# A change to a kernel

A Trainium2 kernel in raw Bass. Each change is traced through the code before it is run; then its result is given, and at the end why.

## The inputs

From the reference program:

~~~python
D_MODEL = 1024
BATCH = 1
SEQ = 1024
DEPTH = 2
DEC_BATCH = 8
DEC_SEQ = 4
PAST_LEN = 256
PAGE_SIZE = 128
N_A_LAYERS = DEPTH // 2
N_B_LAYERS = DEPTH - N_A_LAYERS
D_RNN = D_MODEL
N_LRU_BLOCKS = 8
LRU_BLOCK = D_RNN // N_LRU_BLOCKS
LRU_C = 8.0
CONV_A_WIDTH = 4
N_HEADS = 16
HEAD_DIM = D_MODEL // N_HEADS
D_FF = 3 * D_MODEL
CONV_F_WIDTH = 3
Q_BLOCK = 128
FORGET_BIAS_OFFSET = 3.0
RMS_EPS = 1e-6
kernel_name = "yoco_hawk_fox_convffn_step"
~~~

The reference program's inputs, by name, type and shape:

~~~text
x_prompt: float32 [1, 1024, 1024]
x_sample: float32 [8, 4, 1024]
cache_k: float32 [20, 128, 16, 64]
cache_v: float32 [20, 128, 16, 64]
cache_logf: float32 [20, 128, 16]
state_lru_h: float32 [1, 8, 1024]
state_lru_conv: float32 [1, 8, 3, 1024]
state_ffn_conv: float32 [2, 8, 2, 3072]
page_table: int32 [8, 2]
norm_a_g: float32 [1, 1024]
w_a_in: float32 [1, 1024, 2048]
conv_a_w: float32 [1, 4, 1024]
conv_a_b: float32 [1, 1024]
w_a_gate: float32 [1, 8, 128, 256]
b_a_gate: float32 [1, 8, 256]
lru_lambda: float32 [1, 1024]
w_a_out: float32 [1, 1024, 1024]
norm_f_g: float32 [2, 1024]
w_f_in: float32 [2, 1024, 6144]
conv_f_w: float32 [2, 3, 3072]
conv_f_b: float32 [2, 3072]
w_f_out: float32 [2, 3072, 1024]
norm_kv_g: float32 [1024]
w_kv: float32 [1024, 2064]
b_forget: float32 [16]
norm_b_g: float32 [1, 1024]
w_q: float32 [1, 1024, 1024]
w_o: float32 [1, 1024, 1024]
norm_out_g: float32 [1024]
~~~

## The kernel

This version passes the check below. Parts that the changes do not touch are left out, as marked.

~~~python
from contextlib import ExitStack
import numpy as np
import concourse.bass as bass
from concourse import mybir
F32 = mybir.dt.float32
F32R = mybir.dt.float32r
BF16 = mybir.dt.bfloat16
I32 = mybir.dt.int32
ALU = mybir.AluOpType
ACT = mybir.ActivationFunctionType
P = 128
D = 1024
KT = D // P
SEQ = 1024
DB, DS = 8, 4
NS = DB * DS
T = SEQ + NS
CH = T // 3
TAIL = SEQ - 2 * CH
NH, HD = 16, 64
NHP = NH // 2
# ... lines 22 to 25 left out
FSTEPS = DF // P // FT
FJ = 2 * FT + KT
NQB = SEQ // P
WA, WF = 4, 3
EPS = 1e-6
NEG = -3.0e38
SCALE = HD ** -0.5
DK = PAST + NS
# ... lines 34 to 40 stand in the diff
J_F1 = J_O + KT
J_END = J_F1 + FSTEPS * FJ
# ... lines 43 to 46 left out
def hybrid_step_kernel(nc, ins, outs):
    ctx = ExitStack()
    with ctx:
        base = (nc.sbuf_base + 31) // 32 * 32
        end = [base]
        def at(name, shape, dt, offset):
            return nc.alloc_sbuf_tensor_at(name, shape, dt, offset=offset)
        def region(floats):
            o = end[0]
            end[0] = o + (floats * 4 + 31) // 32 * 32
            assert end[0] <= nc.sbuf_usable_end, (end[0], nc.sbuf_usable_end)
            return o
# ... lines 59 to 66 stand in the diff
        YL = at("YL", [P, KT, T], F32R, o_y + 4 * KT * T)
        WR = at("WR", [P, 2, KT * P], F32, region(2 * KT * P))
        WH = at("WH", [P, 2, KT * P], F32R, region(2 * KT * P))
        WL = at("WL", [P, 2, KT * P], F32R, region(2 * KT * P))
        RS = at("RS", [P, T], F32, region(T))
        o_u = region(2 * T)
        U = at("U", [P, 2, T], F32, o_u)
        gains = at("gains", [P, 6, KT], F32, region(6 * KT))
        ones = at("ones", [P, P], F32, region(P))
# ... lines 76 to 81 stand in the diff
            words = int(np.prod(shape[1:]))
# ... lines 83 to 89 stand in the diff
        GI = at("GI", [P, 2, T], F32, o); o += 8 * T
        TM = at("TM", [P, 2, T], F32, o); o += 8 * T
        XCH = at("XCH", [P, T], F32R, o); o += 4 * T
# ... lines 93 to 101 stand in the diff
        clam = at("clam", [P, KT, 2], F32, o_s + 4 * 64)
# ... lines 103 to 109 stand in the diff
        FW = GW - (WF - 1)
        o = o_y + 8 * FT * T
# ... lines 112 to 121 left out
        VS = at("VS", [P, T], F32, o); o += 4 * T
# ... lines 123 to 157 left out
        psum = ctx.enter_context(nc.psum_tensor("psum", [P, 8, 512], F32))
        def acc(slot):
            return psum[:, 3 * slot:3 * slot + 3, 0:CH]
# ... lines 161 to 163 left out
        gain_ld, ones_ld, const_ld, gw_ld = sem("gain_ld"), sem("ones_ld"), sem("const_ld"), sem("gw_ld")
        x_ld = [sem(f"x_ld{n}") for n in range(KT)]
        raw_ld = [sem("raw_ld0"), sem("raw_ld1")]
        w_gained, w_hi, w_ready = sem("w_gained"), sem("w_hi"), sem("w_ready")
        job_done, acc_read = sem("job_done"), sem("acc_read")
        x_hi, x_lo, sq_done, sq_sum = sem("x_hi"), sem("x_lo"), sem("sq_done"), sem("sq_sum")
        ms_done, sqrt_done, rstd_ready = sem("ms_done"), sem("sqrt_done"), sem("rstd_ready")
        gw_hi, gw_lo, lam_step = sem("gw_hi"), sem("gw_lo"), sem("lam_step")
        a_pad, a_win, a_rows, a_conv = sem("a_pad"), sem("a_win"), sem("a_rows"), sem("a_conv")
        xc_done, xc_hi, xc_lo = sem("xc_done"), sem("xc_hi"), sem("xc_lo")
        gate_mm, gate_rd = sem("gate_mm"), sem("gate_rd")
# ... lines 175 to 180 stand in the diff
        f_c1, f_c2, f_c3, f_gelu = sem("f_c1"), sem("f_c2"), sem("f_c3"), sem("f_gelu")
        h_done, h_hi, h_lo, f_out = sem("h_done"), sem("h_hi"), sem("h_lo"), sem("f_out")
        b_const, fg_one, fg_step, fg_act = sem("b_const"), sem("fg_one"), sem("fg_step"), sem("fg_act")
        lf_ready, lf_out, nf_out = sem("lf_ready"), sem("lf_out"), sem("nf_out")
        lnt, lnx, df_mm, df_rd, qx_zero = sem("lnt"), sem("lnx"), sem("df_mm"), sem("df_rd"), sem("qx_zero")
        nf_ld, sel_ld, mask_ready = sem("nf_ld"), sem("sel_ld"), sem("mask_ready")
# ... lines 187 to 196 left out
        def wait(eng, s, v):
            if not isinstance(v, int) or v > 0:
                eng.wait_ge(s, v)
# ... lines 200 to 212 left out
        def load_weights(sp, src, first, per=0, step=0):
            first, per, step = fixed(first, per, step)
            J, par, (n, _) = first + per * step, first % 2, shape_of(first)
            wait(sp, w_ready, J - 1)
            sp.dma_start(WR[:, par, 0:n], src).then_inc(raw_ld[par], 16)
        def hi_weights(act, first, per=0, step=0):
            first, per, step = fixed(first, per, step)
            if first >= J_END:
                return
            J, par, (n, gained) = first + per * step, first % 2, shape_of(first)
            if gained:
                act.wait_ge(w_gained, J - J_FG + 1)
            else:
                act.wait_ge(raw_ld[par], 16 * (first // 2 + 1 + per // 2 * step))
            wait(act, job_done, J - 1)
            nc.scalar.activation(WH[:, par, 0:n], WR[:, par, 0:n], ACT.Copy).then_inc(w_hi, 1)
        def lo_weights(dve, first, per=0, step=0):
            first, per, step = fixed(first, per, step)
            if first >= J_END:
                return
            J, par, (n, _) = first + per * step, first % 2, shape_of(first)
            dve.wait_ge(w_hi, J + 1)
            nc.vector.tensor_tensor(WL[:, par, 0:n], WR[:, par, 0:n], WH[:, par, 0:n].bitcast(F32),
                                    ALU.subtract).then_inc(w_ready, 1)
        def k_step(k, slot, wslot, xh, xl, nk, m=P):
            wh = WH[:, wslot, k * m:(k + 1) * m]
            wl = WL[:, wslot, k * m:(k + 1) * m]
            for w, x, part in ((wh, xh, 0), (wh, xl, 1), (wl, xh, 2)):
                for c in range(3):
                    mm = nc.tensor.matmul(psum[0:m, 3 * slot + c, 0:CH], w, x[:, k, c * CH:(c + 1) * CH],
# ... lines 243 to 249 stand in the diff
            for k in range(nk):
                if before_k:
                    before_k(k)
# ... lines 253 to 258 stand in the diff
            return RS[:, :] if d == 0 else U[:, d % 2, :]
        def split_hi(act, p, d, ready, value, gain=None, split=True):
            act.wait_ge(ready, value)
            if split and gain is None:
                nc.scalar.activation(XH[:, d, :], X[:, d, :], ACT.Copy).then_inc(x_hi, 1)
            elif split:
# ... lines 265 to 271 stand in the diff
            if gain is None:
                ins_ = nc.vector.tensor_tensor(XL[:, d, :], X[:, d, :], XH[:, d, :].bitcast(F32), ALU.subtract)
            else:
                ins_ = nc.vector.scalar_tensor_tensor(XL[:, d, :], X[:, d, :], gains[:, gain, d:d + 1],
                                                      XH[:, d, :].bitcast(F32), ALU.mult, ALU.subtract)
            ins_.then_inc(x_lo, 1)
# ... lines 278 to 306 stand in the diff
            return x[:, start:start + DB * rows].rearrange("p (b r) -> p b r", r=rows)
        def scaled_in(dve, slot, buf, pad, rows):
# ... lines 309 to 313 left out
            return nc.vector.tensor_tensor(
                windows(buf, pad + SEQ, rows)[:, :, pad:rows],
                psum[:, 3 * slot + 2, TAIL:CH].rearrange("p (b r) -> p b r", r=DS),
# ... lines 317 to 340 stand in the diff
            for n in range(KT):
# ... lines 342 to 366 stand in the diff
            sp.wait_ge(a_out, 48)
            def ffn(L, step):
                first, fs = (J_F0, J_F1)[L], L * FSTEPS + step
                wait(sp, f_c3, 2 * FT * fs)
# ... lines 371 to 387 left out
            sp.wait_ge(job_done, J_FG)
            sp.wait_ge(f_out, 32 * FSTEPS)
            for dst, name in ((C0, "c0"), (C1, "c1"), (CN, "cn"), (DM, "dm"), (bfg, "bfg"),
# ... lines 391 to 403 stand in the diff
                        sp.dma_start(CC[:, b, g * PAGE:(g + 1) * PAGE],
# ... lines 405 to 447 left out
            for d in [3, 4, 0, 5, 6, 1, 7, 2]:
# ... lines 449 to 452 left out
                sp.dma_start(outs["y"][d], X[:, d, :]).then_inc(y_out, 16)
# ... lines 454 to 456 left out
            sp.wait_ge(v_out, 16 * NHP)
# ... lines 458 to 467 stand in the diff
                                      cst[:, n, :, :]).then_inc(a_win, 1)
# ... lines 469 to 490 stand in the diff
            def gain(first, per=0, t=0):
# ... lines 492 to 494 left out
                pool.wait_ge(raw_ld[par], 16 * (first // 2 + 1 + per // 2 * t))
                nc.gpsimd.tensor_tensor(w, w, g.unsqueeze(2).to_broadcast([P, KT, n // KT]),
                                        ALU.mult).then_inc(w_gained, 1)
# ... lines 498 to 500 left out
                add_square(pool, 2, d)
# ... lines 502 to 508 stand in the diff
            gain(J_QKV + 3)
# ... lines 510 to 514 left out
            sum_squares(pool, 3)
# ... lines 516 to 541 stand in the diff
                for c in range(3):
                    act.wait_ge(gate_mm, 3 * n + c + 1)
# ... lines 544 to 550 stand in the diff
                                     scale=clam[:, n, 1:2]).then_inc(tanh_done, 1)
                nc.scalar.activation(GR[:, n % 2, :], GR[:, n % 2, :], ACT.Exp,
                                     scale=clam[:, n, 0:1]).then_inc(a0_done, 1)
            def coefficients(n):
# ... lines 555 to 587 stand in the diff
                                     fst[:, f, :, :], ACT.Copy).then_inc(f_win, 1)
            def ffn(L, step, last):
                first = (J_F0, J_F1)[L]
# ... lines 591 to 695 left out
        def _(pe):
            def stream_ready(p):
                return lambda k: pe.wait_ge(x_lo, KT * p + k + 1)
            def gate_chunk(n, c):
                if c == 0:
# ... lines 701 to 707 stand in the diff
                    wh, wl = GWH[:, n, g * P:(g + 1) * P], GWL[:, n, g * P:(g + 1) * P]
                    nc.tensor.matmul(psum[:, 6 + g, 0:CH], wh, XCH[:, cols], start=True, stop=False)
# ... lines 710 to 726 stand in the diff
                    job(pe, first + j, FJ, step, XH, XL,
                        before_k=stream_ready(1 + 2 * L) if head and j == 0 else None)
# ... lines 729 to 740 left out
            mean_square(pe, 2)
# ... lines 742 to 748 stand in the diff
            pe.wait_ge(b_const, 16 * B_CONSTS)
# ... lines 750 to 870 left out
            for d in range(KT):
                job(pe, J_O + d, 0, 0, YH, YL, before_k=(lambda k: pe.wait_ge(o_lo, k + 1)) if d == 0 else None)
            ffn_layer(1)
            mean_square(pe, 4)
# ... lines 875 to 986 stand in the diff
                def hidden_lo(f):
                    dve.wait_ge(h_hi, L * FSTEPS * FT + f + 1 + FT * step)
                    nc.vector.tensor_tensor(FYL[:, f, :], U[:, f % 2, :], FYH[:, f, :].bitcast(F32),
                                            ALU.subtract).then_inc(h_lo, 1)
# ... lines 991 to 1166 left out
    first = np.where(t[:, None] <= keys[None, :], -1.0 / SCALE, 0.0)
# ... lines 1168 to 1170 left out
    own = (b[:, None] == b[None, :]) & (j[:, None] <= j[None, :])
# ... lines 1172 to 1183 left out
        "cvec": np.tile(np.array([[EPS, 1.0]], f), (P, 1)),
# ... lines 1185 to 1188 left out
def _tiles(w):
    k, m = w.shape
    return np.ascontiguousarray(w.reshape(k // P, P, m // P, P).transpose(2, 1, 0, 3)).reshape(m // P, P, -1)
# ... lines 1192 to 1194 left out
def kernel(x_prompt, x_sample, cache_k, cache_v, cache_logf, state_lru_h, state_lru_conv, state_ffn_conv,
# ... lines 1196 to 1203 left out
    w_in = a["w_a_in"][0]
# ... lines 1205 to 1208 left out
    order = [g * nft + FT * s + f for s in range(FSTEPS) for f in range(FT) for g in range(2)]
    arrays = {
# ... lines 1211 to 1217 stand in the diff
                                  _vec(a["lru_lambda"][0])[:, :, None]], axis=2)),
        "conv_state": c(_vec(a["state_lru_conv"][0]).transpose(0, 3, 1, 2)),
# ... lines 1220 to 1242 left out
    ins = {n: nc.dram_tensor(f"in_{n}", v.shape, mybir.dt.from_np(v.dtype), kind="ExternalInput").ap()
           for n, v in arrays.items()}
# ... lines 1245 to 1264 left out
~~~

## The check

Each version is built for the chip and then run in the instruction-level simulator with its race detector on. The run must end, and the outputs must be finite and agree with the reference within bounds. A version can fail by a data race, a semaphore race, a deadlock, NaN or inf, wrong values, a read of memory that it has not written, or a refusal by the build. The simulator fills memory that was never written with NaN and refuses most reads of bytes that still belong to an earlier tile.

## Change 1, to the kernel above

~~~diff
--- before.py
+++ after.py
@@ -34,7 +34,11 @@
 POOL_TILES = 3
 B_CONSTS = 6 + DB * NPG
 UNITS = 1 + 2 * NQB
-J_REC, J_BR, J_AOUT, J_F0 = 0, KT, 2 * KT, 3 * KT
+J_AOUT, J_F0 = 2 * KT, 3 * KT
+def rec_job(n):
+    return max(2 * n - 1, 0)
+def branch_job(n):
+    return min(2 * n + 2, J_AOUT - 1)
 J_FG = J_F0 + FSTEPS * FJ
 J_QKV = J_FG + 1
 J_O = J_QKV + 3 * NHP
@@ -59,8 +63,10 @@
         def sem(name):
             return ctx.enter_context(nc.semaphore(name))
         X = at("X", [P, KT, T], F32, region(KT * T))
-        XH = at("XH", [P, KT, T], F32R, region(KT * T))
-        XL = at("XL", [P, KT, T], F32R, region(KT * T))
+        o_x = region(2 * KT * T)
+        end_x = o_x + 8 * KT * T
+        XH = at("XH", [P, KT, T], F32R, o_x)
+        XL = at("XL", [P, KT, T], F32R, o_x + 4 * KT * T)
         o_y = region(2 * KT * T)
         end_y = o_y + 8 * KT * T
         YH = at("YH", [P, KT, T], F32R, o_y)
@@ -76,6 +82,7 @@
         ident = at("ident", [P, P], F32, region(P))
         cvec = at("cvec", [P, 2], F32, region(8))
         ptab = at("ptab", [1, DB * NPG], I32, region(16))
+        rcol = at("rcol", [P, 16], F32, region(16))
         o_c = region(800)
         o_s = region(488)
         def lay(o, name, shape, dt):
@@ -83,7 +90,7 @@
             return at(name, shape, dt, o), o + (4 * words + 31) // 32 * 32
         RW = SEQ + WA - 1 + DB * (DS + WA - 1)
         CW = RW - (WA - 1)
-        o = o_y
+        o = o_x
         RB, o_xc = lay(o, "RB", [P, 2, RW], F32)
         XC, o = lay(o_xc, "XC", [P, 2, RW], F32)
         GR = at("GR", [P, 2, T], F32, o); o += 8 * T
@@ -93,9 +100,9 @@
         XCL = at("XCL", [P, T], F32R, o); o += 4 * T
         GWH = at("GWH", [P, KT, 2 * P], F32R, o); o += 8 * KT * P
         GWL = at("GWL", [P, KT, 2 * P], F32R, o); o += 8 * KT * P
-        assert o <= end_y
-        GWR = at("GWR", [P, KT, 2 * P], F32, o_u)
-        hS = at("hS", [P, KT, DB, DS + 1], F32, o_xc)
+        assert o <= end_x
+        GWR = at("GWR", [P, KT, 2 * P], F32, o_xc)
+        SQ = [GR[:, 0, :], GR[:, 1, :], GI[:, 0, :], GI[:, 1, :], TM[:, 0, :], TM[:, 1, :], U[:, 0, :], U[:, 1, :]]
         aS = at("aS", [P, KT, DB, DS + 1], F32, o_c)
         bS = at("bS", [P, KT, DB, DS + 1], F32, o_c + 4 * 320)
         apar = at("apar", [P, KT, 8], F32, o_s)
@@ -103,7 +110,7 @@
         cst = at("cst", [P, KT, DB, WA - 1], F32, o_s + 4 * 80)
         cop = at("cop", [P, KT, WA - 1], F32, o_s + 4 * 272)
         cos = at("cos", [P, KT, DB, WA - 1], F32, o_s + 4 * 296)
-        hl = at("hl", [P, KT, 1 + DB], F32, o_s + 4 * 80)
+        hl = at("hl", [P, KT, 1 + DB], F32, o_c + 4 * 640)
         FYH = at("FYH", [P, FT, T], F32R, o_y)
         FYL = at("FYL", [P, FT, T], F32R, o_y + 4 * FT * T)
         GW = SEQ + WF - 1 + DB * (DS + WF - 1)
@@ -175,6 +182,8 @@
         tanh_done, a0_done, m_done, mm2_done = sem("tanh_done"), sem("a0_done"), sem("m_done"), sem("mm2_done")
         a_done, root_done, ix_done, b_done = sem("a_done"), sem("root_done"), sem("ix_done"), sem("b_done")
         scan_done, hs_done, h_dec = sem("scan_done"), sem("hs_done"), sem("h_dec")
+        sq_acc, root_ready, rc_ready, rs_t = sem("sq_acc"), sem("root_ready"), sem("rc_ready"), sem("rs_t")
+        rs_act, rs_dve, x_free = sem("rs_act"), sem("rs_dve"), sem("x_free")
         br_gelu, y_done, y_hi, y_lo = sem("br_gelu"), sem("y_done"), sem("y_hi"), sem("y_lo")
         a_out = sem("a_out")
         f_pad, f_par, f_win, f_rows = sem("f_pad"), sem("f_par"), sem("f_win"), sem("f_rows")
@@ -243,7 +252,7 @@
                                           start=(k == 0 and part == 0), stop=(k == nk - 1 and part == 2),
                                           skip_group_check=True)
             return mm
-        def job(pe, first, per, step, xh, xl, nk=KT, before_k=None, after_k=None, m=P):
+        def job(pe, first, per, step, xh, xl, nk=KT, before_k=None, after_k=None, m=P, freed=None):
             J, par = first + per * step, first % 2
             pe.wait_ge(w_ready, J + 1)
             wait(pe, acc_read, J - 1)
@@ -253,6 +262,8 @@
                 mm = k_step(k, par, par, xh, xl, nk, m)
                 if k == nk - 1:
                     mm.then_inc(job_done, 1)
+                elif freed is not None:
+                    mm.then_inc(freed, 1)
                 if after_k:
                     after_k(k)
         def square_to(d):
@@ -265,7 +276,7 @@
                 nc.scalar.activation(XH[:, d, :], X[:, d, :], ACT.Identity,
                                      scale=gains[:, gain, d:d + 1]).then_inc(x_hi, 1)
             if d >= 3:
-                act.wait_ge(sq_sum, 7 * p + d - 2)
+                act.wait_ge(sq_sum, 7 * (p - 1) + d - 2)
             nc.scalar.activation(square_to(d), X[:, d, :], ACT.Square).then_inc(sq_done, 1)
         def split_lo(dve, p, d, gain=None):
             dve.wait_ge(x_hi, KT * p + d + 1)
@@ -278,29 +289,29 @@
         def add_square(pool, p, d):
             pool.wait_ge(sq_done, KT * p + d + 1)
             if d >= 2:
-                pool.wait_ge(sq_sum, 7 * p + d - 1)
+                pool.wait_ge(sq_sum, 7 * (p - 1) + d - 1)
             nc.gpsimd.tensor_tensor(RS[:, :], RS[:, :], square_to(d), ALU.add).then_inc(sq_sum, 1)
         def sum_squares(pool, p):
             for d in range(1, KT):
                 add_square(pool, p, d)
         PIECES = [(6, 0, 512), (7, 512, SEQ), (6, SEQ, T)]
         def mean_square(pe, p):
-            pe.wait_ge(sq_sum, 7 * (p + 1))
+            pe.wait_ge(sq_sum, 7 * p)
             for c, (bank, a, b) in enumerate(PIECES):
                 if c == 2:
-                    pe.wait_ge(sqrt_done, 3 * p + 1)
+                    pe.wait_ge(sqrt_done, 3 * (p - 1) + 1)
                 nc.tensor.matmul(psum[:, bank, 0:b - a], ones[:, :], RS[:, a:b],
                                  start=True, stop=True).then_inc(ms_done, 1)
         def root(act, p):
             for c, (bank, a, b) in enumerate(PIECES):
-                act.wait_ge(ms_done, 3 * p + c + 1)
+                act.wait_ge(ms_done, 3 * (p - 1) + c + 1)
                 nc.scalar.activation(RS[:, a:b], psum[:, bank, 0:b - a], ACT.Sqrt,
                                      bias=cvec[:, 0:1]).then_inc(sqrt_done, 1)
         def inverse(dve, p):
             for c, (_, a, b) in enumerate(PIECES):
-                dve.wait_ge(sqrt_done, 3 * p + c + 1)
+                dve.wait_ge(sqrt_done, 3 * (p - 1) + c + 1)
                 nc.vector.reciprocal(RS[:, a:b], RS[:, a:b]).then_inc(rstd_ready, 1)
-            dve.wait_ge(rstd_ready, 3 * (p + 1))
+            dve.wait_ge(rstd_ready, 3 * p)
         def thirds(x):
             return x.rearrange("p (a b) -> p a b", a=3)
         def windows(x, start, rows):
@@ -317,24 +328,6 @@
                 RS[:, SEQ:T].rearrange("p (b r) -> p b r", r=DS), ALU.mult)
         def scaled(dve, slot, out):
             return nc.vector.tensor_tensor(thirds(out), acc(slot), thirds(RS[:, :]), ALU.mult)
-        def i_times_xc(pool, n):
-            pool.wait_ge(gate_rd, 6 * (n + 1))
-            nc.gpsimd.tensor_tensor(GI[:, n % 2, :], GI[:, n % 2, :], XC[:, n % 2, 0:T],
-                                    ALU.mult).then_inc(ix_done, 1)
-        def decay_of_state(pool, n):
-            pool.wait_ge(mm2_done, n + 1)
-            nc.gpsimd.tensor_scalar(aS[:, n, :, 1:], TM[:, n % 2, SEQ:T].rearrange("p (b r) -> p b r", r=DS),
-                                    -1.0, 1.0, ALU.mult, ALU.add).then_inc(a_done, 1)
-            nc.gpsimd.tensor_scalar(TM[:, n % 2, 0:SEQ], TM[:, n % 2, 0:SEQ], -1.0, 1.0,
-                                    ALU.mult, ALU.add).then_inc(a_done, 1)
-        def input_of_state(pool, n):
-            pool.wait_ge(root_done, n + 1)
-            pool.wait_ge(ix_done, n + 1)
-            nc.gpsimd.tensor_tensor(bS[:, n, :, 1:], GI[:, n % 2, SEQ:T].rearrange("p (b r) -> p b r", r=DS),
-                                    GR[:, n % 2, SEQ:T].rearrange("p (b r) -> p b r", r=DS),
-                                    ALU.mult).then_inc(b_done, 1)
-            nc.gpsimd.tensor_tensor(GI[:, n % 2, 0:SEQ], GI[:, n % 2, 0:SEQ], GR[:, n % 2, 0:SEQ],
-                                    ALU.mult).then_inc(b_done, 1)
         block = ctx.enter_context(nc.Block())
         @block.sync
         def _(sp):
@@ -342,25 +335,25 @@
                 sp.dma_start(X[:, n, :], ins["xT"][n]).then_inc(x_ld[n], 16)
                 if n == 0:
                     sp.dma_start(gains[:, :, :], ins["gains"]).then_inc(gain_ld, 16)
-                    sp.dma_start(ones[:, :], ins["ones"]).then_inc(ones_ld, 16)
-                    sp.dma_start(cvec[:, :], ins["cvec"]).then_inc(ones_ld, 16)
-                    load_weights(sp, ins["wa"][0], 0)
-            load_weights(sp, ins["wa"][1], 1)
+                if n < 2:
+                    load_weights(sp, ins["wa"][n], n)
+            sp.dma_start(ones[:, :], ins["ones"]).then_inc(ones_ld, 16)
+            sp.dma_start(ident[:, :], ins["ident"]).then_inc(ones_ld, 16)
+            sp.dma_start(cvec[:, :], ins["cvec"]).then_inc(ones_ld, 16)
             sp.dma_start(apar[:, :, :], ins["apar"]).then_inc(const_ld, 16)
             sp.dma_start(cst[:, :, :, :], ins["conv_state"]).then_inc(const_ld, 16)
             sp.dma_start(bS[:, :, :, :], ins["h0"]).then_inc(const_ld, 16)
-            sp.dma_start(ident[:, :], ins["ident"]).then_inc(const_ld, 16)
             sp.dma_start(ptab[:, :], ins["pages"]).then_inc(const_ld, 16)
-            sp.wait_ge(sq_sum, 7)
             sp.dma_start(GWR[:, :, :], ins["wg"]).then_inc(gw_ld, 16)
-            for J in range(2, J_F0):
+            for J in range(2, J_AOUT + 3):
                 load_weights(sp, ins["wa"][J], J)
-                n = J - 12
-                if 0 <= n < KT:
-                    sp.wait_ge(y_done, n + 1)
-                    sp.dma_start(X[:, n, :], ins["xT"][n]).then_inc(x_ld[n], 16)
+            for n in range(KT):
+                sp.wait_ge(y_lo, n + 1)
+                sp.dma_start(X[:, n, :], ins["xT"][n]).then_inc(x_ld[n], 16)
+                if n >= 3:
+                    load_weights(sp, ins["wa"][J_AOUT + n], J_AOUT + n)
             sp.wait_ge(a_rows, 2 * KT)
-            sp.wait_ge(h_dec, 3)
+            sp.wait_ge(h_dec, 2 * KT)
             sp.dma_start(outs["conv_p"], cop[:, :, :]).then_inc(a_out, 16)
             sp.dma_start(outs["conv_s"], cos[:, :, :, :]).then_inc(a_out, 16)
             sp.dma_start(outs["hlast"], hl[:, :, :]).then_inc(a_out, 16)
@@ -391,13 +384,13 @@
                               (maskF, "mask")):
                 sp.dma_start(dst[:, :], ins[name]).then_inc(b_const, 16)
             load_weights(sp, ins["wqkv"][0, 2], J_QKV + 2)
-            sp.wait_ge(const_ld, 80)
+            sp.wait_ge(const_ld, 64)
             page = [sp.value_load(ptab[0:1, j:j + 1], min_val=0, max_val=ins["clf"].shape[0] - 1)
                     for j in range(DB * NPG)]
             for b in range(DB):
                 for g in range(NPG):
                     sp.dma_start(LP[:, g, b, :], ins["clf"][page[NPG * b + g]]).then_inc(b_const, 16)
-            sp.wait_ge(sq_sum, 7 * 3)
+            sp.wait_ge(sq_sum, 7 * 2)
             def load_cache(name, hp):
                 for b in range(DB):
                     for g in range(NPG):
@@ -458,10 +451,10 @@
             sp.wait_ge(lf_out, 16)
         @block.gpsimd
         def _(pool):
+            nc.gpsimd.memset(rcol[:, :], 1.0).then_inc(a_pad, 1)
             nc.gpsimd.memset(RB[:, :, 0:WA - 1], 0.0).then_inc(a_pad, 1)
             nc.gpsimd.memset(aS[:, :, :, 0:1], 0.0).then_inc(a_pad, 1)
-            sum_squares(pool, 0)
-            pool.wait_ge(const_ld, 80)
+            pool.wait_ge(const_ld, 64)
             def conv_rows(n):
                 wait(pool, xc_done, 2 * (n - 1))
                 nc.gpsimd.tensor_copy(windows(RB[:, n % 2, :], WA - 1 + SEQ, DS + WA - 1)[:, :, 0:WA - 1],
@@ -469,22 +462,13 @@
             conv_rows(0)
             conv_rows(1)
             for n in range(KT):
-                pool.wait_ge(acc_read, J_REC + n + 1)
+                pool.wait_ge(acc_read, rec_job(n) + 1)
                 nc.gpsimd.tensor_copy(cop[:, n, :], RB[:, n % 2, SEQ:SEQ + WA - 1]).then_inc(a_rows, 1)
                 nc.gpsimd.tensor_copy(cos[:, n, :, :],
                                       windows(RB[:, n % 2, :], WA - 1 + SEQ, DS + WA - 1)[:, :, DS:]
                                       ).then_inc(a_rows, 1)
-                if n >= 2:
-                    i_times_xc(pool, n - 2)
                 if n + 2 < KT:
                     conv_rows(n + 2)
-                if n >= 2:
-                    decay_of_state(pool, n - 2)
-                    input_of_state(pool, n - 2)
-            for n in (KT - 2, KT - 1):
-                i_times_xc(pool, n)
-                decay_of_state(pool, n)
-                input_of_state(pool, n)
             sum_squares(pool, 1)
             pool.wait_ge(job_done, J_F0)
             nc.gpsimd.memset(GB[:, 0:WF - 1], 0.0).then_inc(f_pad, 1)
@@ -502,7 +486,7 @@
             gain(J_QKV + 1)
             nc.gpsimd.memset(ON16[:, :], 1.0).then_inc(fg_one, 1)
             pool.wait_ge(b_const, 16 * B_CONSTS)
-            pool.wait_ge(const_ld, 80)
+            pool.wait_ge(ones_ld, 48)
             nc.gpsimd.tensor_copy(identB[:, :], ident[:, :]).then_inc(mask_ready, 1)
             nc.gpsimd.tensor_copy(maskB[:, :], maskF[:, :]).then_inc(mask_ready, 1)
             gain(J_QKV + 2)
@@ -516,26 +500,39 @@
             pool.wait_ge(job_done, J_F1)
             nc.gpsimd.memset(GB[:, 0:WF - 1], 0.0).then_inc(f_pad, 1)
             sum_squares(pool, 4)
-            pool.wait_ge(rstd_ready, 15)
+            pool.wait_ge(rstd_ready, 12)
             for d in range(POOL_TILES):
                 pool.wait_ge(y_gained, d + 1)
                 nc.gpsimd.tensor_tensor(X[:, d, :], X[:, d, :], RS[:, :], ALU.mult).then_inc(yp_done, 1)
         @block.scalar
         def _(act):
+            act.wait_ge(a_pad, 1)
+            nc.scalar.activation(rcol[:, 9:10], rcol[:, 10:11], ACT.Sqrt).then_inc(root_ready, 1)
             act.wait_ge(gain_ld, 16)
             for d in range(KT):
-                split_hi(act, 0, d, x_ld[d], 16, gain=0)
-                if d == 0:
-                    hi_weights(act, 0)
-            hi_weights(act, 1)
-            act.wait_ge(ones_ld, 32)
-            root(act, 0)
+                act.wait_ge(x_ld[d], 16)
+                nc.scalar.activation(YH[:, d, :], X[:, d, :], ACT.Identity,
+                                     scale=gains[:, 0, d:d + 1]).then_inc(x_hi, 1)
+                nc.scalar.activation(SQ[d], X[:, d, :], ACT.Square).then_inc(sq_done, 1)
+                if d < 2:
+                    hi_weights(act, d)
+            act.wait_ge(ones_ld, 48)
+            act.wait_ge(ms_done, 1)
+            nc.scalar.activation(rcol[:, 0:8], psum[:, 6, 0:8], ACT.Sqrt, bias=cvec[:, 0:1]).then_inc(root_ready, 1)
+            nc.scalar.activation(rcol[0:NS, 8:9], psum[0:NS, 6, 8:9], ACT.Sqrt,
+                                 bias=cvec[0:NS, 0:1]).then_inc(root_ready, 1)
+            act.wait_ge(rs_t, 2)
+            nc.scalar.activation(RS[:, 512:SEQ], psum[:, 6, :], ACT.Copy).then_inc(rs_act, 1)
+            act.wait_ge(gw_ld, 16)
+            nc.scalar.activation(GWH[:, :, :], GWR[:, :, :], ACT.Copy).then_inc(gw_hi, 1)
             for func, n in ((ACT.Exp, 1), (ACT.Ln, 2)):
                 act.wait_ge(lam_step, n)
                 nc.scalar.activation(clam[:, :, 0], clam[:, :, 0], func,
                                      bias=(0.0 if func == ACT.Exp else cvec[:, 1:2])).then_inc(lam_step, 1)
-            act.wait_ge(gw_ld, 16)
-            nc.scalar.activation(GWH[:, :, :], GWR[:, :, :], ACT.Copy).then_inc(gw_hi, 1)
+            def conv_hi(n):
+                act.wait_ge(xc_done, 2 * (n + 1))
+                wait(act, gate_mm, 3 * n)
+                nc.scalar.activation(XCH[:, :], XC[:, n % 2, 0:T], ACT.Copy).then_inc(xc_hi, 1)
             def gates(n):
                 if n >= 2:
                     act.wait_ge(scan_done, n - 1)
@@ -544,7 +541,6 @@
                     for bank, out, bias in ((6, GR, 5), (7, GI, 6)):
                         nc.scalar.activation(out[:, n % 2, c * CH:(c + 1) * CH], psum[:, bank, 0:CH],
                                              ACT.Sigmoid, bias=apar[:, n, bias:bias + 1]).then_inc(gate_rd, 1)
-            def decay(n):
                 act.wait_ge(gate_rd, 6 * (n + 1))
                 act.wait_ge(lam_step, 5)
                 nc.scalar.activation(TM[:, n % 2, :], GR[:, n % 2, :], ACT.Tanh,
@@ -555,33 +551,47 @@
                 act.wait_ge(mm2_done, n + 1)
                 nc.scalar.activation(GR[:, n % 2, :], GR[:, n % 2, :], ACT.Sqrt,
                                      scale=-1.0).then_inc(root_done, 1)
+                nc.scalar.activation(TM[:, n % 2, 0:SEQ], TM[:, n % 2, 0:SEQ], ACT.Identity,
+                                     bias=cvec[:, 1:2], scale=-1.0).then_inc(a_done, 1)
+                nc.scalar.activation(aS[:, n, :, 1:], TM[:, n % 2, SEQ:T].rearrange("p (b r) -> p b r", r=DS),
+                                     ACT.Identity, bias=cvec[:, 1:2], scale=-1.0).then_inc(a_done, 1)
+            def branch(n):
+                act.wait_ge(acc_read, branch_job(n) + 1)
+                nc.scalar.activation(U[:, n % 2, :], U[:, n % 2, :], ACT.Gelu_apprx_tanh).then_inc(br_gelu, 1)
             def y_split_hi(n):
-                act.wait_ge(y_done, n + 1)
-                nc.scalar.activation(YH[:, n, :], U[:, n % 2, :], ACT.Copy).then_inc(y_hi, 1)
-            for w in range(1, J_F0 + 1):
-                hi_weights(act, w + 1)
-                if 0 <= w - 9 < KT:
-                    act.wait_ge(acc_read, w)
-                    nc.scalar.activation(U[:, (w - 9) % 2, :], U[:, (w - 9) % 2, :],
-                                         ACT.Gelu_apprx_tanh).then_inc(br_gelu, 1)
-                if 0 <= w - 2 < KT:
-                    gates(w - 2)
-                if w - 1 < KT:
-                    n = w - 1
-                    act.wait_ge(xc_done, 2 * (n + 1))
-                    wait(act, gate_mm, 3 * n)
-                    nc.scalar.activation(XCH[:, :], XC[:, n % 2, 0:T], ACT.Copy).then_inc(xc_hi, 1)
-                if 0 <= w - 3 < KT:
-                    coefficients(w - 3)
-                if 0 <= w - 2 < KT:
-                    decay(w - 2)
-                if 0 <= w - 10 < KT - 1:
-                    y_split_hi(w - 10)
-                if w == 16:
-                    y_split_hi(KT - 1)
-                if w > J_AOUT:
-                    d = w - 1 - J_AOUT
-                    split_hi(act, 1, d, acc_read, J_AOUT + d + 1, gain=1)
+                if n < KT - 1:
+                    act.wait_ge(x_free, n + 1)
+                else:
+                    act.wait_ge(job_done, J_AOUT)
+                act.wait_ge(y_done, 2 * (n + 1))
+                nc.scalar.activation(YH[:, n, :], X[:, n, :], ACT.Copy).then_inc(y_hi, 1)
+            hi_weights(act, 2)
+            hi_weights(act, 3)
+            conv_hi(0)
+            for n in range(KT - 1):
+                gates(n)
+                if n == 0:
+                    conv_hi(1)
+                else:
+                    hi_weights(act, rec_job(n + 1) + 2)
+                    conv_hi(n + 1)
+                hi_weights(act, branch_job(n) + 2)
+                coefficients(n)
+                branch(n)
+            for n in range(4):
+                y_split_hi(n)
+            gates(KT - 1)
+            for n in range(4, 6):
+                y_split_hi(n)
+            coefficients(KT - 1)
+            y_split_hi(6)
+            hi_weights(act, J_AOUT + 1)
+            branch(KT - 1)
+            y_split_hi(KT - 1)
+            act.wait_ge(a_rows, 2 * KT)
+            for d in range(KT):
+                hi_weights(act, J_AOUT + d + 2)
+                split_hi(act, 1, d, acc_read, J_AOUT + d + 1, gain=1)
             root(act, 1)
             def conv_rows(f):
                 nc.scalar.activation(windows(GB[:, :], WF - 1 + SEQ, DS + WF - 1)[:, :, 0:WF - 1],
@@ -701,7 +711,8 @@
                     pe.wait_ge(xc_lo, n + 1)
                     if n == 0:
                         pe.wait_ge(gw_lo, 1)
-                        pe.wait_ge(sqrt_done, 3)
+                        pe.wait_ge(rs_act, 1)
+                        pe.wait_ge(rs_dve, 2)
                 wait(pe, gate_rd, 2 * (3 * n + c))
                 cols = slice(c * CH, (c + 1) * CH)
                 for g in range(2):
@@ -710,17 +721,49 @@
                     nc.tensor.matmul(psum[:, 6 + g, 0:CH], wh, XCL[:, cols], start=False, stop=False)
                     mm = nc.tensor.matmul(psum[:, 6 + g, 0:CH], wl, XCH[:, cols], start=False, stop=True)
                 mm.then_inc(gate_mm, 1)
-            for J in range(J_F0):
-                if J < J_AOUT:
-                    n = J - 2
-                    job(pe, J, 0, 0, XH, XL, before_k=stream_ready(0) if J == 0 else None,
-                        after_k=(lambda k: gate_chunk(n, k - 2) if k in (2, 3, 4) else None) if 0 <= n < KT else None)
-                    if J == 0:
-                        pe.wait_ge(ones_ld, 32)
-                        mean_square(pe, 0)
-                else:
-                    job(pe, J, 0, 0, YH, YL,
-                        before_k=(lambda k: pe.wait_ge(y_lo, k + 1)) if J == J_AOUT else None)
+            for k in range(KT):
+                pe.wait_ge(x_lo, k + 1)
+                for J in range(2):
+                    if k == 0:
+                        pe.wait_ge(w_ready, J + 1)
+                    mm = k_step(k, J, J, YH, YL, KT)
+                    if k == KT - 1:
+                        mm.then_inc(job_done, 1)
+            pe.wait_ge(ones_ld, 48)
+            pe.wait_ge(sq_acc, KT - 1)
+            for i in range(9):
+                m = min(P, T - P * i)
+                mm = nc.tensor.matmul(psum[0:m, 6, i:i + 1], SQ[0][:, P * i:P * i + m], ones[:, 0:1],
+                                      start=(i == 0), stop=(i == 8), skip_group_check=True)
+            mm.then_inc(ms_done, 1)
+            pe.wait_ge(rc_ready, 1)
+            for i in range(8):
+                mm = nc.tensor.transpose(psum[:, 7 - i // 4, P * (i % 4):P * (i % 4 + 1)],
+                                         rcol[:, i:i + 1].to_broadcast([P, P]), ident[:, :])
+                if i % 4 == 3:
+                    mm.then_inc(rs_t, 1)
+            pe.wait_ge(rs_dve, 1)
+            nc.tensor.transpose(psum[:, 7, 0:NS], rcol[0:NS, 8:9].to_broadcast([NS, P]),
+                                ident[0:NS, 0:NS]).then_inc(rs_t, 1)
+            for J in range(2, J_AOUT):
+                n = J // 2 - 1 if J == 2 else (J - 1) // 2
+                last = J == J_AOUT - 1
+                def between(k):
+                    if (J == 2 or J % 2) and k in (2, 3, 4):
+                        gate_chunk(n, k - 2)
+                job(pe, J, 0, 0, YH, YL, after_k=between, freed=x_free if last else None)
+            for J in (J_AOUT, J_AOUT + 1):
+                pe.wait_ge(w_ready, J + 1)
+                pe.wait_ge(acc_read, J - 1)
+                for k in range(KT - 1):
+                    if J == J_AOUT:
+                        pe.wait_ge(y_lo, k + 1)
+                    k_step(k, J % 2, J % 2, YH, YL, KT)
+            pe.wait_ge(y_lo, KT)
+            for J in (J_AOUT, J_AOUT + 1):
+                k_step(KT - 1, J % 2, J % 2, YH, YL, KT).then_inc(job_done, 1)
+            for J in range(J_AOUT + 2, J_F0):
+                job(pe, J, 0, 0, YH, YL)
             def ffn(L, step, head=False):
                 first = (J_F0, J_F1)[L]
                 for j in range(2 * FT):
@@ -742,7 +785,7 @@
             job(pe, J_QKV, 0, 0, XH, XL)
             job(pe, J_QKV + 1, 0, 0, XH, XL)
             pe.wait_ge(lf_ready, 1)
-            pe.wait_ge(sqrt_done, 9)
+            pe.wait_ge(sqrt_done, 6)
             nc.tensor.transpose(O_ps[0:NS, 0:NH], VS[0:NH, SEQ:T], ident[0:NH, 0:NH]).then_inc(lnt, 1)
             job(pe, J_QKV + 2, 0, 0, XH, XL)
             pe.wait_ge(acc_read, J_QKV + 3)
@@ -875,112 +918,156 @@
         @block.vector
         def _(dve):
             for d in range(KT):
-                split_lo(dve, 0, d, gain=0)
-                if d == 0:
-                    lo_weights(dve, 0)
-            lo_weights(dve, 1)
-            dve.wait_ge(const_ld, 80)
+                dve.wait_ge(x_hi, d + 1)
+                nc.vector.scalar_tensor_tensor(YL[:, d, :], X[:, d, :], gains[:, 0, d:d + 1],
+                                               YH[:, d, :].bitcast(F32), ALU.mult, ALU.subtract).then_inc(x_lo, 1)
+                if d < 2:
+                    lo_weights(dve, d)
+                if d > 0:
+                    dve.wait_ge(sq_done, d + 1)
+                    wait(dve, sq_acc, d - 1)
+                    nc.vector.tensor_tensor(SQ[0], SQ[0], SQ[d], ALU.add).then_inc(sq_acc, 1)
+            dve.wait_ge(root_ready, 3)
+            nc.vector.reciprocal(rcol[:, 0:9], rcol[:, 0:9]).then_inc(rc_ready, 1)
+            dve.wait_ge(rs_t, 1)
+            nc.vector.tensor_copy(RS[:, 0:512], psum[:, 7, :]).then_inc(rs_dve, 1)
+            dve.wait_ge(rs_t, 3)
+            nc.vector.tensor_copy(RS[:, SEQ:T], psum[:, 7, 0:NS]).then_inc(rs_dve, 1)
+            dve.wait_ge(const_ld, 64)
             nc.vector.scalar_tensor_tensor(clam[:, :, 0], apar[:, :, 7], -1.0, apar[:, :, 7],
                                            ALU.mult, ALU.min).then_inc(lam_step, 1)
-            inverse(dve, 0)
+            dve.wait_ge(gw_hi, 1)
+            nc.vector.tensor_tensor(GWL[:, :, :], GWR[:, :, :], GWH[:, :, :].bitcast(F32),
+                                    ALU.subtract).then_inc(gw_lo, 1)
             dve.wait_ge(lam_step, 3)
             nc.vector.scalar_tensor_tensor(clam[:, :, 1], apar[:, :, 7], 0.0, clam[:, :, 0],
                                            ALU.min, ALU.subtract).then_inc(lam_step, 1)
             dve.wait_ge(lam_step, 4)
             nc.vector.tensor_scalar(clam[:, :, 0], clam[:, :, 1], 8.0, None, ALU.mult)
             nc.vector.tensor_scalar(clam[:, :, 1], clam[:, :, 1], -4.0, None, ALU.mult).then_inc(lam_step, 1)
-            dve.wait_ge(gw_hi, 1)
-            nc.vector.tensor_tensor(GWL[:, :, :], GWR[:, :, :], GWH[:, :, :].bitcast(F32),
-                                    ALU.subtract).then_inc(gw_lo, 1)
-            def tail_b(n):
+            dve.wait_ge(rs_act, 1)
+            dve.wait_ge(rs_dve, 2)
+            def rec_in(n):
+                J, b = rec_job(n), n % 2
+                dve.wait_ge(job_done, J + 1)
+                if n >= 2:
+                    dve.wait_ge(a_rows, 2 * (n - 1))
+                scaled_in(dve, J % 2, RB[:, b, :], WA - 1, DS + WA - 1).then_inc(acc_read, 1)
+                lo_weights(dve, J + 2)
+            def conv(n):
+                b = n % 2
+                if n == 0:
+                    dve.wait_ge(a_pad, 3)
+                    dve.wait_ge(gw_lo, 1)
+                if n >= 2:
+                    dve.wait_ge(ix_done, n - 1)
+                dve.wait_ge(a_win, n + 1)
+                dve.wait_ge(acc_read, rec_job(n) + 1)
+                nc.vector.tensor_scalar(XC[:, b, 0:CW], RB[:, b, 3:RW], apar[:, n, 3:4], apar[:, n, 4:5],
+                                        ALU.mult, ALU.add).then_inc(a_conv, 1)
+                for s in (2, 1):
+                    dve.wait_ge(a_conv, 3 * n + 3 - s)
+                    nc.vector.scalar_tensor_tensor(XC[:, b, 0:CW], RB[:, b, s:s + CW], apar[:, n, s:s + 1],
+                                                   XC[:, b, 0:CW], ALU.mult, ALU.add).then_inc(a_conv, 1)
+                dve.wait_ge(a_conv, 3 * n + 3)
+                nc.vector.scalar_tensor_tensor(XC[:, b, 0:SEQ], RB[:, b, 0:SEQ], apar[:, n, 0:1],
+                                               XC[:, b, 0:SEQ], ALU.mult, ALU.add).then_inc(xc_done, 1)
+                nc.vector.scalar_tensor_tensor(
+                    XC[:, b, SEQ:T].rearrange("p (b r) -> p b r", r=DS),
+                    windows(RB[:, b, :], SEQ + 3, DS + 3)[:, :, 0:DS], apar[:, n, 0:1],
+                    windows(XC[:, b, :], SEQ + 3, DS + 3)[:, :, 0:DS],
+                    ALU.mult, ALU.add).then_inc(xc_done, 1)
+            def conv_lo(n):
+                dve.wait_ge(xc_hi, n + 1)
+                nc.vector.tensor_tensor(XCL[:, :], XC[:, n % 2, 0:T], XCH[:, :].bitcast(F32),
+                                        ALU.subtract).then_inc(xc_lo, 1)
+            def complement(n):
+                dve.wait_ge(tanh_done, n + 1)
+                dve.wait_ge(a0_done, n + 1)
+                nc.vector.scalar_tensor_tensor(TM[:, n % 2, :], GR[:, n % 2, :], 1.0, TM[:, n % 2, :],
+                                               ALU.add, ALU.mult).then_inc(m_done, 1)
+            def minus_square(n):
+                dve.wait_ge(m_done, n + 1)
+                nc.vector.scalar_tensor_tensor(GR[:, n % 2, :], TM[:, n % 2, :], 2.0, TM[:, n % 2, :],
+                                               ALU.subtract, ALU.mult).then_inc(mm2_done, 1)
+            def i_times_xc(n):
+                dve.wait_ge(gate_rd, 6 * (n + 1))
+                nc.vector.tensor_tensor(GI[:, n % 2, :], GI[:, n % 2, :], XC[:, n % 2, 0:T],
+                                        ALU.mult).then_inc(ix_done, 1)
+            def branch_in(n):
+                J = branch_job(n)
+                dve.wait_ge(job_done, J + 1)
+                scaled(dve, J % 2, U[:, n % 2, :]).then_inc(acc_read, 1)
+                lo_weights(dve, J + 2)
+            def state(n):
+                b = n % 2
+                dve.wait_ge(root_done, n + 1)
+                dve.wait_ge(ix_done, n + 1)
+                nc.vector.tensor_tensor(GI[:, b, 0:SEQ], GI[:, b, 0:SEQ], GR[:, b, 0:SEQ], ALU.mult).then_inc(b_done, 1)
+                nc.vector.tensor_tensor(bS[:, n, :, 1:], GI[:, b, SEQ:T].rearrange("p (b r) -> p b r", r=DS),
+                                        GR[:, b, SEQ:T].rearrange("p (b r) -> p b r", r=DS), ALU.mult).then_inc(b_done, 1)
+                dve.wait_ge(a_done, 2 * (n + 1))
                 dve.wait_ge(b_done, 2 * (n + 1))
-                dve.wait_ge(a_done, 2 * (n + 1))
-                nc.vector.tensor_tensor_scan(X[:, n, 0:SEQ], TM[:, n % 2, 0:SEQ], GI[:, n % 2, 0:SEQ], 0.0,
+                nc.vector.tensor_tensor_scan(X[:, n, 0:SEQ], TM[:, b, 0:SEQ], GI[:, b, 0:SEQ], 0.0,
                                              ALU.mult, ALU.add).then_inc(scan_done, 1)
+                own = [t[:, n, :, :].rearrange("p b r -> p (b r)") for t in (bS, aS)]
+                nc.vector.tensor_tensor_scan(own[0], own[1], own[0], 0.0, ALU.mult, ALU.add).then_inc(hs_done, 1)
+                dve.wait_ge(scan_done, n + 1)
+                nc.vector.tensor_copy(hl[:, n, 0:1], X[:, n, SEQ - 1:SEQ]).then_inc(h_dec, 1)
+                dve.wait_ge(hs_done, n + 1)
+                nc.vector.tensor_copy(hl[:, n, 1:], bS[:, n, :, DS]).then_inc(h_dec, 1)
             def branch_y(n):
+                b = n % 2
                 dve.wait_ge(br_gelu, n + 1)
-                nc.vector.tensor_tensor(U[:, n % 2, :], U[:, n % 2, :], X[:, n, :], ALU.mult).then_inc(y_done, 1)
-            def branch_lo(n):
+                dve.wait_ge(h_dec, 2 * (n + 1))
+                nc.vector.tensor_tensor(X[:, n, 0:SEQ], U[:, b, 0:SEQ], X[:, n, 0:SEQ], ALU.mult).then_inc(y_done, 1)
+                nc.vector.tensor_tensor(X[:, n, SEQ:T].rearrange("p (b r) -> p b r", r=DS),
+                                        U[:, b, SEQ:T].rearrange("p (b r) -> p b r", r=DS),
+                                        bS[:, n, :, 1:], ALU.mult).then_inc(y_done, 1)
+            def y_split_lo(n):
                 dve.wait_ge(y_hi, n + 1)
-                nc.vector.tensor_tensor(YL[:, n, :], U[:, n % 2, :], YH[:, n, :].bitcast(F32),
+                nc.vector.tensor_tensor(YL[:, n, :], X[:, n, :], YH[:, n, :].bitcast(F32),
                                         ALU.subtract).then_inc(y_lo, 1)
-            for w in range(1, J_F0 + 1):
-                J, n3 = w - 1, w - 3
-                if 0 <= n3 < KT:
-                    dve.wait_ge(tanh_done, n3 + 1)
-                    dve.wait_ge(a0_done, n3 + 1)
-                    nc.vector.scalar_tensor_tensor(TM[:, n3 % 2, :], GR[:, n3 % 2, :], 1.0, TM[:, n3 % 2, :],
-                                                   ALU.add, ALU.mult).then_inc(m_done, 1)
+            rec_in(0)
+            conv(0)
+            rec_in(1)
+            conv_lo(0)
+            conv(1)
+            for n in range(KT - 1):
+                if n == 0:
+                    conv_lo(1)
+                    complement(0)
+                    minus_square(0)
+                else:
+                    rec_in(n + 1)
+                    complement(n)
+                    conv(n + 1)
+                    minus_square(n)
+                    conv_lo(n + 1)
+                i_times_xc(n)
+                branch_in(n)
+                state(n)
+                branch_y(n)
+            for n in range(4):
+                y_split_lo(n)
+            complement(KT - 1)
+            minus_square(KT - 1)
+            y_split_lo(4)
+            y_split_lo(5)
+            i_times_xc(KT - 1)
+            y_split_lo(6)
+            branch_in(KT - 1)
+            state(KT - 1)
+            branch_y(KT - 1)
+            y_split_lo(KT - 1)
+            for d in range(KT):
+                J = J_AOUT + d
                 dve.wait_ge(job_done, J + 1)
-                if J < J_BR:
-                    if J >= 2:
-                        dve.wait_ge(a_rows, 2 * (J - 1))
-                    scaled_in(dve, J % 2, RB[:, J % 2, :], WA - 1, DS + WA - 1).then_inc(acc_read, 1)
-                elif J < J_AOUT:
-                    n = J - J_BR
-                    wait(dve, y_lo, n - 1)
-                    scaled(dve, J % 2, U[:, n % 2, :]).then_inc(acc_read, 1)
-                else:
-                    d = J - J_AOUT
-                    dve.wait_ge(x_ld[d], 32)
-                    nc.vector.tensor_tensor(thirds(X[:, d, :]), acc(J % 2), thirds(X[:, d, :]),
-                                            ALU.add).then_inc(acc_read, 1)
+                dve.wait_ge(x_ld[d], 32)
+                nc.vector.tensor_tensor(thirds(X[:, d, :]), acc(J % 2), thirds(X[:, d, :]),
+                                        ALU.add).then_inc(acc_read, 1)
                 lo_weights(dve, J + 2)
-                if 0 <= n3 < KT:
-                    dve.wait_ge(m_done, n3 + 1)
-                    nc.vector.scalar_tensor_tensor(GR[:, n3 % 2, :], TM[:, n3 % 2, :], 2.0, TM[:, n3 % 2, :],
-                                                   ALU.subtract, ALU.mult).then_inc(mm2_done, 1)
-                if J < J_BR:
-                    b = J % 2
-                    if J == 0:
-                        dve.wait_ge(a_pad, 2)
-                    if J >= 2:
-                        dve.wait_ge(ix_done, J - 1)
-                    dve.wait_ge(a_win, J + 1)
-                    dve.wait_ge(acc_read, J + 1)
-                    nc.vector.tensor_scalar(XC[:, b, 0:CW], RB[:, b, 3:RW], apar[:, J, 3:4], apar[:, J, 4:5],
-                                            ALU.mult, ALU.add).then_inc(a_conv, 1)
-                    for s in (2, 1):
-                        dve.wait_ge(a_conv, 3 * J + 3 - s)
-                        nc.vector.scalar_tensor_tensor(XC[:, b, 0:CW], RB[:, b, s:s + CW], apar[:, J, s:s + 1],
-                                                       XC[:, b, 0:CW], ALU.mult, ALU.add).then_inc(a_conv, 1)
-                    dve.wait_ge(a_conv, 3 * J + 3)
-                    nc.vector.scalar_tensor_tensor(XC[:, b, 0:SEQ], RB[:, b, 0:SEQ], apar[:, J, 0:1],
-                                                   XC[:, b, 0:SEQ], ALU.mult, ALU.add).then_inc(xc_done, 1)
-                    nc.vector.scalar_tensor_tensor(
-                        XC[:, b, SEQ:T].rearrange("p (b r) -> p b r", r=DS),
-                        windows(RB[:, b, :], SEQ + 3, DS + 3)[:, :, 0:DS], apar[:, J, 0:1],
-                        windows(XC[:, b, :], SEQ + 3, DS + 3)[:, :, 0:DS],
-                        ALU.mult, ALU.add).then_inc(xc_done, 1)
-                if J < J_BR:
-                    dve.wait_ge(xc_hi, J + 1)
-                    nc.vector.tensor_tensor(XCL[:, :], XC[:, J % 2, 0:T], XCH[:, :].bitcast(F32),
-                                            ALU.subtract).then_inc(xc_lo, 1)
-                if 0 <= n3 < KT:
-                    tail_b(n3)
-                if w == 10:
-                    dve.wait_ge(b_done, 2 * KT)
-                    dve.wait_ge(a_done, 2 * KT)
-                    nc.vector.tensor_tensor_scan(hS[:, :, :, :].rearrange("p n b r -> p (n b r)"),
-                                                 aS[:, :, :, :].rearrange("p n b r -> p (n b r)"),
-                                                 bS[:, :, :, :].rearrange("p n b r -> p (n b r)"), 0.0,
-                                                 ALU.mult, ALU.add).then_inc(hs_done, 1)
-                    dve.wait_ge(hs_done, 1)
-                    dve.wait_ge(scan_done, KT)
-                    nc.vector.tensor_copy(X[:, :, SEQ:T].rearrange("p n (b r) -> p n b r", r=DS),
-                                          hS[:, :, :, 1:]).then_inc(h_dec, 1)
-                    nc.vector.tensor_copy(hl[:, :, 0], X[:, :, SEQ - 1]).then_inc(h_dec, 1)
-                    nc.vector.tensor_copy(hl[:, :, 1:], hS[:, :, :, DS]).then_inc(h_dec, 1)
-                    dve.wait_ge(h_dec, 3)
-                if 0 <= w - 10 < KT - 1:
-                    branch_y(w - 10)
-                    if w == 16:
-                        branch_y(KT - 1)
-                    branch_lo(w - 10)
-                    if w == 16:
-                        branch_lo(KT - 1)
-                if w > J_AOUT:
-                    split_lo(dve, 1, J - J_AOUT, gain=1)
+                split_lo(dve, 1, d, gain=1)
             inverse(dve, 1)
             def ffn(L, step, last):
                 first = (J_F0, J_F1)[L]
@@ -1211,7 +1298,8 @@
         "xT": c(x.T).reshape(KT, P, T),
         "gains": c(np.stack([_vec(g) for g in (a["norm_a_g"][0], a["norm_f_g"][0], a["norm_kv_g"],
                                               a["norm_b_g"][0], a["norm_f_g"][1], a["norm_out_g"])], axis=1)),
-        "wa": np.concatenate([_tiles(w_in[:, D:]), _tiles(w_in[:, :D]), _tiles(a["w_a_out"][0])]),
+        "wa": np.concatenate([np.concatenate([_tiles(w_in[:, D:]), _tiles(w_in[:, :D])])[np.argsort(
+            [rec_job(n) for n in range(KT)] + [branch_job(n) for n in range(KT)])], _tiles(a["w_a_out"][0])]),
         "wg": c(a["w_a_gate"][0].transpose(1, 0, 2)),
         "apar": c(np.concatenate([_vec(a["conv_a_w"][0]).transpose(0, 2, 1), _vec(a["conv_a_b"][0])[:, :, None],
                                   a["b_a_gate"][0].reshape(KT, 2, P).transpose(2, 0, 1),
~~~

### Trace

1. Hunks in order.
- Constants: `rec_job` and `branch_job` replace J_REC and J_BR.
- Layout: XH/XL sit at `o_x`. RB, XC, GR, GI, TM, XCH, XCL, GWH and GWL move from `o_y` to `o_x`. GWR moves onto XC. SQ aliases GR/GI/TM/U; hS goes; `rcol` is new; `hl` moves to o_c+4*640.
- Semaphores: sq_acc, root_ready, rc_ready, rs_t, rs_act, rs_dve and x_free are new. `job` gains `freed`.
- Counts: sq_sum, sqrt_done, ms_done and rstd_ready waits are rebased from p to p-1.
- SP: load order, const_ld 64 and ones_ld 48, X reload behind y_lo.
- Pool: loses sum 0 and the state arithmetic, and sets rcol.
- ACT: first norm through rcol, new gate/branch/split order.
- PE: jobs 0 and 1 interleaved, banks 6 and 7 for statistics, gate chunks placed in J=2 and odd J, jobs 16 and 17 interleaved.
- DVE: whole first layer rewritten.
- Host: `wa` permuted to match.

2. Job numbering. `rec_job` gives 0,1,3,5,7,9,11,13. `branch_job` gives 2,4,6,8,10,12,14 and min(16,15)=15. Together they cover 0..15 once, and argsort of that permutation orders the tiles by job. DVE drains rec0, rec1, branch0 (2), rec2 (3), ..., rec7 (13), branch6 (14), branch7 (15), so acc_read matches J+1 each time.

3. Layout bytes. RB and XC take 2*1083*4=8664, padded to 8672 each. GR/GI/TM take 8448 each, XCH/XCL 4224 each, GWH/GWL 8192 each. The sum is 17344+25344+8448+16384=67520, against 67584 for the region, so `assert o <= end_x` holds. GWR needs 8192 bytes inside XC's 8672. hl needs 72 floats at 640, ending at 712 of 800.

4. Does XC overwrite GWR too soon? GWR is read by ACT (gw_hi) and DVE (gw_lo). `conv(0)` has `dve.wait_ge(gw_lo, 1)`, and gw_lo itself follows gw_hi. Closed. GWR is loaded with no wait, but nothing earlier uses those bytes.

5. First norm. ACT writes SQ[d] and increments sq_done. DVE adds into SQ[0] behind `sq_done, d + 1` and `sq_acc, d - 1`. PE waits sq_acc 7, then writes nine one-column outputs in bank 6, m=128 eight times and m=32 last. Only i=0 starts. By the Trainium skill's PSUM page that clears the bank's bits in all four quadrants, and later columns overwrite where the bit is clear. Values are correct, assuming `ones` holds the mean factor as `mean_square` requires. The group ends in one `mm.then_inc(ms_done, 1)`.

6. rcol. Pool sets all 16 columns to 1.0 before the ACT warm-up behind a_pad 1. root_ready reaches 3 (warm-up, 0:8, 8:9), and DVE waits 3. Column 8 on partitions 32..127 still holds 1.0, so the reciprocal reads written data. Transposes i=0..3 fill bank 7, i=4..7 bank 6; DVE copies bank 7 on rs_t 1, ACT bank 6 on rs_t 2. The third output waits `rs_dve, 1` before reusing bank 7. The first gate chunk waits rs_act 1 and rs_dve 2 before taking both banks. Ordered.

7. Can the main loop stall? n=0: ACT gates(0) needs gate_mm 1..3 from J=2, whose chunk needs xc_lo 1; DVE gives it after rec_in(1). `hi_weights(4)` waits job_done 3, which needs only gates(0). n=1: DVE rec_in(2) needs job_done 4; job 3's chunks need xc_lo 2 and gate_rd 6, 8 and 10, all supplied. `lo_weights(5)` needs w_hi 6, given after gates(1). State(1) needs root_done 2 from coefficients(1), after minus_square(1). The middle trips repeat this.

8. Tail. In J=15 chunk (7,0) waits gate_rd 42, already reached by gates(6). x_free 4 comes at k=3, before chunk (7,1) waits for 44. ACT's y_split_hi(0..3) needs x_free up to 4, then gates(7) frees the chunk. x_free reaches 7 at k=6 and n=7 uses job_done 16. `hi_weights(17)` waits job_done 16; branch_in(7) gives acc_read 16 and w_ready 18. Jobs 16/17 wait acc_read 15 and 16, then y_lo 8 for the last k. No cycle.

9. Reuse of YH/YL and X. YH[n] is written after x_free n+1, carried by the last matmul of step n; the skill's TensorE page has MATMULs completing in program order. X[n] is reloaded behind y_lo n+1, after YH and YL both read it; hl's read of X[n] precedes y_done on DVE. XH over RB: `act.wait_ge(a_rows, 2 * KT)` covers the pool reads.

10. Rebased counters. sq_sum: phase 0 no longer increments it, and the first pool sum gives 7, matching `7 * p` at p=1. sqrt_done: phase 0 uses root_ready, so base 0 is right. rstd_ready: phase 0 uses rc_ready, so 3p is right. sq_done, x_hi and x_lo still get 8 in phase 0 and keep KT*p.

11. Is ms_done also at 0 when phase 1 begins? `root` waits `ms_done, 3 * (p - 1) + c + 1`: 1, 2, 3 for p=1. But step 5 left ms_done at 1. So p=1, c=0 waits for 1 and passes at once. No printed line clears it.

12. Followed on ACT. After `split_hi(act, 1, 7, ...)` issues the Square (sq_done 16), `root(act, 1)` runs Sqrt from psum bank 6 into RS[:, 0:512]. Pool's add for d=7 waits for sq_done 16 and then reads and writes RS; nothing orders that with ACT's write. PE's `mean_square(pe, 1)` waits sq_sum 7, then reads RS[0:512] and writes bank 6; nothing orders ACT's read of bank 6 behind it.
For c=1 ACT waits 2, which PE's c=0 matmul gives while its c=1 matmul into bank 7 may be running. For c=2 ACT waits 3, given before the third matmul. Every later p is one ahead as well. No wait hangs, since the count is only too high.

13. Could another ACT wait cover it? Before root come acc_read 24, w_hi work and sq_sum 5 (7*0+7-2). sq_sum 5 leaves the d=6 and d=7 adds open. Not closed.

14. Weighing. Layout, job order and first-norm operands hold, and no earlier stall or unwritten read appears. The surplus ms_done increment leaves RS and PSUM banks 6/7 unordered among ACT, pool and PE on every schedule. Wrong values would follow, but the race detector should meet the unordered accesses first. The forecast is a data race in the second norm.

Verdict before the run: it fails with a data race (chance of passing: 4 in 100).

### Result

The version failed with a data race.

~~~text
RaceCondition: Single-core race (core 0)
WRITE(RS_57) without proper synchronization with prior op WRITE(RS_57) which is Pool instruction #38, but this WRITE is only synchronized with Pool instructions through #37.
Prior Instruction I-2058 :  PL TensorTensor wait:S[sq_sum]>=5 out=[dt.float32@RS_57_set:[[1056, 128], [1, 1056]]] in=[dt.float32@RS_57_set:[[1056, 128], [1, 1056]], dt.float32@U_58_set:[[2112, 128], [1, 1056]]] op=AluOpType.add  update:S[sq_sum]++1
Current Instruction I-2550 : ACT Activation wait:S[ms_done]>=1 out=[dt.float32@RS_57_set:[[1056, 128], [1, 512]]] in=[dt.float32@psum_set+3072:[[4096, 128], [1, 512]], dt.float32@cvec_62_set:[[2, 128], [1, 1]], 1, 0] func=ActivationFunctionType.Sqrt  update:S[sqrt_done]++1
~~~

## Trying a fix

Steps 11 and 12 found it. The message's ACT Sqrt waits for `ms_done` 1, the first norm's leftover. Its unordered Pool write #38, waiting for `sq_sum` 5, is the d=6 add; ACT had synchronized only through #37. The first norm needs its own semaphore.

~~~diff
--- before.py
+++ after.py
@@ -184,5 +184,5 @@
         scan_done, hs_done, h_dec = sem("scan_done"), sem("hs_done"), sem("h_dec")
         sq_acc, root_ready, rc_ready, rs_t = sem("sq_acc"), sem("root_ready"), sem("rc_ready"), sem("rs_t")
-        rs_act, rs_dve, x_free = sem("rs_act"), sem("rs_dve"), sem("x_free")
+        rs_act, rs_dve, x_free, col_done = sem("rs_act"), sem("rs_dve"), sem("x_free"), sem("col_done")
         br_gelu, y_done, y_hi, y_lo = sem("br_gelu"), sem("y_done"), sem("y_hi"), sem("y_lo")
         a_out = sem("a_out")
@@ -518,5 +518,5 @@
                     hi_weights(act, d)
             act.wait_ge(ones_ld, 48)
-            act.wait_ge(ms_done, 1)
+            act.wait_ge(col_done, 1)
             nc.scalar.activation(rcol[:, 0:8], psum[:, 6, 0:8], ACT.Sqrt, bias=cvec[:, 0:1]).then_inc(root_ready, 1)
             nc.scalar.activation(rcol[0:NS, 8:9], psum[0:NS, 6, 8:9], ACT.Sqrt,
@@ -736,5 +736,5 @@
                 mm = nc.tensor.matmul(psum[0:m, 6, i:i + 1], SQ[0][:, P * i:P * i + m], ones[:, 0:1],
                                       start=(i == 0), stop=(i == 8), skip_group_check=True)
-            mm.then_inc(ms_done, 1)
+            mm.then_inc(col_done, 1)
             pe.wait_ge(rc_ready, 1)
             for i in range(8):
~~~

`ms_done` now stays at 0 until `mean_square(pe, 1)`, so root's waits for 1, 2 and 3 each name their own matmul, which follows `sq_sum` 7; later norms line up too. The first norm keeps its order through `col_done`. One more semaphore is taken, likely within the 256 on the core, of which some are reserved. The run had already reached the second norm, so the rewritten first layer is mostly exercised. A hidden fault in later reuse of the moved buffers remains the main risk. Chance of passing: 88 in 100.

The patched version passed the check.

The run confirms the cause: the race is gone and nothing later in the run fails the check, though the patched version was not run on a chip. The patch cures the fault. `root(act, 1)` now waits for the matmul that it reads, and no overlap or part of the change is given up. The price is one semaphore, and the pass shows that it fits. The printed code shows no other place to mend.

## Why change 1 failed

A wait for a count orders an event only if the count cannot be reached without that event's own increment or another that comes only after the event has completed. That follows from the code's arithmetic. In the passing kernel phase 0 gave `ms_done` exactly 3 and phase 1 waited from 4.

A chip would be exposed too. The Trainium skill's PSUM page makes an ACT read beside a TensorE write in one bank and quadrant an error (not run).

The trace in hindsight. The forecast before the first run was right, by the right cause. Steps 11 to 13 decided it and hold: the surplus count, its path to RS, and the check that no other ACT wait closes it.

Recounted and found to hold: 67520 bytes against 67584 in step 3, `gate_rd` 42 and 44 and `x_free` 7 in step 8, and `acc_read` 24 in step 13.

The patched version's pass bears out, for the simulator, what steps 3 to 10 concluded on layout, job order, aliasing and the tail. The PE side of step 12, on banks 6 and 7, has the same cause and goes with the same repair; no message shows it. Step 5 rested on the unprinted contents of `ones`, and said so.

To carry over. When a phase is taken out of a counted semaphore's sequence and later waits are rebased, list every remaining increment of that semaphore and check that those made before the first rebased phase add up to the new base; one surplus increment can let each later wait pass one event early.
